# A change to a kernel

A Trainium2 kernel in raw Bass. Each change is traced through the code before it is run; then its result is given, and at the end why.

## The inputs

From the reference program:

~~~python
D_MODEL = 1024
BATCH = 1
SEQ = 256
DEPTH = 1
M_HEADS = 4
M_HEAD_DIM = 128
M_WIDTH = M_HEADS * M_HEAD_DIM
M_CONV = 4
M_CHUNK = 64
A_HEADS = 8
A_HEAD_DIM = 64
A_WIDTH = A_HEADS * A_HEAD_DIM
MOBA_BLOCK = 256
MOBA_TOPK = 3
Q_BLOCK = 64
ROPE_THETA = 10000.0
D_FF = ((8 * D_MODEL + 3 * 256 - 1) // (3 * 256)) * 256
N_MOD = 6
IN_SPLITS = (M_WIDTH, M_WIDTH, M_WIDTH, M_WIDTH, M_HEADS, M_HEADS, A_WIDTH, A_WIDTH, A_WIDTH, D_MODEL, D_MODEL)
D_IN = 4 * M_WIDTH + 2 * M_HEADS + 3 * A_WIDTH + 2 * D_MODEL
F_GATE_OFFSET = 4 * M_WIDTH + M_HEADS
RMS_EPS = 1e-6
POOL_WINDOWS = (2, 4, 8, 16)
N_POOL_GROUPS = len(POOL_WINDOWS)
POOL_GROUP_DIM = D_MODEL // 8
POOL_WIDTH = N_POOL_GROUPS * POOL_GROUP_DIM
SSD_WIDTH = D_MODEL
SSD_HEAD_DIM = 64
SSD_HEADS = SSD_WIDTH // SSD_HEAD_DIM
SSD_GROUPS = 2
HEADS_PER_GROUP = SSD_HEADS // SSD_GROUPS
SSD_STATE = 128
SSD_CONV = 4
SSD_CHUNK = 128
CONV_DIM = SSD_WIDTH + 2 * SSD_GROUPS * SSD_STATE
PEER_HEADS = 8
D_KEY = 256
def setup_inputs(seed=0):
    out = dict(first_inputs(seed))
    for name, value in second_inputs(seed + 1).items():
        if name != "x":
            out[name + "_2"] = value
    return out
def setup_inputs(seed=0):
    import zlib
    import numpy as np
    out = dict(_drawn_inputs(seed))
    spreads = {}
    factors = {'ada_b': 2.704,
     'norm1_g': 8.0,
     'norm2_g': 7.099,
     'conv_b': 64.0,
     'm_norm_g': 8.0,
     'norm_mix_2': 6.003,
     'norm_ffn_2': 22.064,
     'pool_b_2': 8.0,
     'pool_scale_2': 3.61,
     'conv_b_2': 21.836,
     'd_skip_2': 200.0,
     'ssd_norm_2': 36.118,
     'norm_final_2': 25.711}
    for name, (base, spread) in spreads.items():
        noise = np.random.default_rng([zlib.crc32(name.encode()), seed]).standard_normal(out[name].shape)
        drawn = base * np.exp(spread * noise) if base else spread * noise
        out[name] = jnp.asarray(drawn.astype(out[name].dtype))
    for name, factor in factors.items():
        out[name] = (out[name] * factor).astype(out[name].dtype)
    return out
~~~

## The kernel

This version passes the check below. Parts that the changes do not touch are left out, as marked.

~~~python
from contextlib import ExitStack, contextmanager
import concourse.bass as bass
from concourse import mybir
F32 = mybir.dt.float32
F32R = mybir.dt.float32r
I32 = mybir.dt.int32
U32 = mybir.dt.uint32
ALU = mybir.AluOpType
ACT = mybir.ActivationFunctionType
AX = mybir.AxisListType
P = 128
T = 256
NT = T // P
D = 1024
KC = D // P
MH, MD = 4, 128
# ... lines 17 to 27 left out
QH, NK, TOPK = 8, 128, 16
EPS = 1e-6
# ... lines 30 to 52 left out
RING_A = (("tok_v", 4), ("gates", 1), ("mixers", 40), ("ssq2", 1), ("gate", 22),
          ("ssq_both", 1), ("win2_z", 8), ("ssd_decay", 20), ("x_scale", 1), ("ssq_ssd", 1), ("ssq_ffn", 1), ("query", 16),
          ("experts", 128), ("ssq_final", 1))
RING_D = (("ssq1", 1), ("tok_qk", 4), ("qk", 8), ("gate_cols", 1), ("attn_scores", 8), ("m_decay", 4), ("m_scores", 4),
# ... lines 57 to 72 left out
A_AT, D_AT = starts(RING_A), starts(RING_D)
BESIDE_Z = {8: ("qkT", 0), 9: ("qkT", 2), 10: ("qkT", 4), 11: ("qkT", 6), 17: ("probsT", 0), 18: ("probsT", 2),
            19: ("probsT", 4), 20: ("probsT", 6), 21: ("attn", 0), 22: ("attn", 2)}
MIXER_BANKS = {}
# ... lines 77 to 93 left out
    before = {c: c.n for c in per}
# ... lines 95 to 101 left out
class Own:
    def __init__(self, eng, sem):
        self.eng, self.sem, self.count = eng, sem, Count()
    def __call__(self, ins):
        ins.then_inc(self.sem, 1)
        self.count.n += 1
        self.eng.wait_ge(self.sem, self.count.value())
class Fill:
    def __init__(self, pe, psum, ready, drained):
        self.pe, self.psum, self.ready, self.drained, self.count = pe, psum, ready, drained, Count()
    def bank(self):
        n = self.count.n
        self.count.n += 1
        assert n >= BANKS or self.count.loop is None
        if n >= BANKS:
            self.pe.wait_ge(self.drained, self.count.value(BANKS))
        return self.psum[:, n % BANKS, :]
    def full(self, ins):
        ins.then_inc(self.ready, 1)
class Empty:
    def __init__(self, eng, psum, ready, drained):
        self.eng, self.psum, self.ready, self.drained, self.count = eng, psum, ready, drained, Count()
    def bank(self):
        n = self.count.n
        self.count.n += 1
        self.eng.wait_ge(self.ready, self.count.value())
        return self.psum[:, n % BANKS, :]
    def free(self, ins, settle=False):
        ins.then_inc(self.drained, 1)
        if settle:
            self.eng.wait_ge(self.drained, self.count.value())
def two_mixers_program(nc, x, c, c_2, pos, cols_in, bias_tok, pool_w, keys, ada, ada2, gates, tok, feat, proj,
                       wout, gateup, down, dt, win2, wout2, query, expert_down, expert_up, out):
    with ExitStack() as ctx:
# ... lines 136 to 138 left out
        def sem(name):
            if name not in sems:
                sems[name] = ctx.enter_context(nc.semaphore(name))
            return sems[name]
        psA = ctx.enter_context(nc.psum_tensor("psA", [P, BANKS, 512], F32))
# ... lines 144 to 166 left out
        eps = sb("eps", [P, 1])
# ... lines 168 to 187 left out
        ADA_SLOTS = 4
# ... lines 189 to 196 left out
        c_banks = psA[:, 2:4, :].rearrange("p b n -> p (b n)")
# ... lines 198 to 201 left out
        xn = temp(KC, T)
# ... lines 203 to 209 left out
        nd = part(arena, ADA_SLOTS * D + 2 * D, NT * MH, MD + 1)
        TOKS_AT = ADA_SLOTS * D + 2 * D + 2048 + Z_N * T
# ... lines 212 to 214 left out
        yaT = part(arena, TOKS_AT, 4, T)
        ymT = part(arena, TOKS_AT + 1024, MH, T)
        PROBS_AT = TOKS_AT + 2048 + 1024 + NT * MH * (MD + 1) + 2048 + 2048 + 2048
        y_hi, y_lo = split_in("y", PROBS_AT - 2048, 8)
# ... lines 219 to 224 left out
        after = ADA_SLOTS * D + 2 * D
# ... lines 226 to 266 left out
        m_cols = part(small, 0, 2, MH, NT)
# ... lines 268 to 271 left out
        m_stat = part(small, 80, 5, NT * MH)
# ... lines 273 to 310 left out
        def sel(h, heads):
            return ident[0:heads, h:h + 1].broadcast_to([heads, P])
# ... lines 313 to 315 left out
        a_ready, a_drained = sem("a_ready"), sem("a_drained")
        d_ready, d_drained = sem("d_ready"), sem("d_drained")
        block = ctx.enter_context(nc.Block())
        @block.sync
        def _(sp):
# ... lines 321 to 324 left out
            sp.dma_start(c_row[:, 0, :], c.broadcast_to([P, D])).then_inc(sem("c_in"), 16)
            sp.dma_start(bias_rows[0:TOK_BLOCKS, 0:512], bias_tok[:, :]).then_inc(sem("bias_in"), 16)
            units, adas = Count(), Count()
# ... lines 328 to 337 left out
            def load_ada(src):
                n = adas.n
                adas.n += 1
                if n >= ADA_SLOTS:
                    sp.wait_ge(ada_used, adas.value(ADA_SLOTS))
                sp.dma_start(ada_ring[:, n % ADA_SLOTS, :], src).then_inc(ada_full[n % ADA_SLOTS], 16)
            def stream(src, n, beside=None):
                turns, rest = divmod(n, 4)
                with repeat(sp, turns, {units: 4, adas: 4} if beside else {units: 4}) as i:
                    for j in range(4):
                        load(src(i * 4 + j))
                        if beside:
                            load_ada(beside(i * 4 + j))
                for j in range(turns * 4, n):
                    load(src(j))
            tok_chunks = tok.rearrange("(b q) p n -> p b q n", b=TOK_BLOCKS)
            for kc in range(KC):
                load_ada(ada[kc])
                load_ada(ada[KC + kc])
                load(tok_chunks[:, 0:2, kc // 2, kc % 2 * 512:kc % 2 * 512 + 512], 512)
                if kc % 2 == 0:
# ... lines 359 to 366 stand in the diff
                    load_ada(ada[adas.n])
                if u == 12:
# ... lines 369 to 385 stand in the diff
                    if j % 2 == 1:
                        load_ada(ada2[i * 4 + j // 2])
                    if j % 4 == 3:
                        load_ada(ada2[i * 2 + (j // 4 + 20)])
            stream(lambda u: down[u], 8, lambda u: ada[u + 40])
            stream(lambda u: down[u + 8], 8, lambda u: ada2[u + 30])
            for j in range(6):
                load(down[16 + j])
                if j < 2:
                    load_ada(ada2[38 + j])
            load(dt[0])
            stream(lambda u: win2[u], 24)
            sp.wait_ge(d_drained, D_AT["down"] + 4)
# ... lines 399 to 401 left out
            for u in range(16):
                load(query[u])
                if u % 2 == 1:
                    load_ada(ada2[u // 2 + 40])
# ... lines 406 to 412 left out
        def _(pool):
# ... lines 414 to 425 left out
            def lower_weights(n_units):
                for _ in range(2 * n_units):
# ... lines 428 to 450 left out
        def _(act):
            A = Empty(act, psA, a_ready, a_drained)
# ... lines 453 to 458 left out
            nc.scalar.copy(bias_hi[rows, :], bias_rows[rows, 0:512]).then_inc(sem("bias_hi"), 1)
# ... lines 460 to 463 left out
            def split_half():
# ... lines 465 to 471 left out
                nc.scalar.copy(w_hi[:, n % SLOTS * HALF:(n % SLOTS + 1) * HALF],
                               raw[:, n % 8 * HALF:(n % 8 + 1) * HALF]).then_inc(hi_ready, 1)
            def split(n_units=1):
                for _ in range(2 * n_units):
                    split_half()
            def table_of_roots():
                nc.scalar.activation(one_root, eps[:, 0:1], ACT.Sqrt)
# ... lines 479 to 485 left out
            def roots_of(name):
                if name == "ssq_both":
# ... lines 488 to 491 left out
                    nc.scalar.activation(roots[:, 0, :], sums[:, 0, :], ACT.Sqrt,
                                         bias=eps[:, 0:1]).then_inc(sem("x_roots"), 1)
                    nc.scalar.activation(roots[:, 1, :], sums[:, 1, :], ACT.Sqrt,
                                         bias=eps_both).then_inc(sem("roots"), 1)
                else:
                    A.free(nc.scalar.activation(rms[:, :], A.bank()[:, 0:T], ACT.Sqrt, bias=eps[:, 0:1]))
            def norm_modulated(name, sq, shifts, ready=None):
# ... lines 499 to 501 left out
                for j in range(KC):
                    norm_modulated.n += 1
                    act.wait_ge(sem("xn_ready"), norm_modulated.n)
                    nc.scalar.activation(h_hi[:, j, :], sq[:, j, :], ACT.Identity, bias=shifts[:, j:j + 1],
# ... lines 506 to 508 left out
            for k in range(KC // 2):
                act.wait_ge(sem(f"x_in{k // 2}"), 16)
                nc.scalar.activation(xn[:, 2 * k:2 * k + 2, :], xT[:, 2 * k:2 * k + 2, :], ACT.Square,
# ... lines 512 to 514 left out
            def c_to_banks():
                for k in range(2):
                    nc.scalar.copy(c_banks[:, k * 512:(k + 1) * 512],
                                   c_row[:, 0, k * 512:(k + 1) * 512]).then_inc(sem("c_banks"), 1)
            c_to_banks()
            act.wait_ge(d_ready, D_AT["ssq1"] + 1)
            nc.scalar.activation(rms[:, :], psD[:, D_AT["ssq1"] % BANKS, 0:T], ACT.Sqrt,
                                 bias=eps[:, 0:1]).then_inc(d_drained, 1)
            act.wait_ge(sem("angles"), 1)
            nc.scalar.activation(trig[:, 0:2, :, :], trig[:, 0:2, :, :], ACT.Sin).then_inc(sem("trig"), 1)
            def first_h(j):
                act.wait_ge(ada_used, 2 * j + 2)
                nc.scalar.activation(scale_cols[:, 0, j:j + 1], mods[:, 0, KC + j:KC + j + 1], ACT.Identity,
                                     bias=scale_b[:, j:j + 1], scale=col("norm1", j))
                own(nc.scalar.activation(mods[:, 0, j:j + 1], mods[:, 0, j:j + 1], ACT.Identity,
                                         bias=col("ada_b", j), scale=1.0))
                act.wait_ge(sem("x_inverted"), j + 1)
                own(nc.scalar.activation(xn[:, j, :], xn[:, j, :], ACT.Identity, bias=mods[:, 0, j:j + 1],
                                         scale=scale_cols[:, 0, j:j + 1]))
                nc.scalar.copy(h_hi[:, j, :], xn[:, j, :]).then_inc(sem("h_hi"), 1)
# ... lines 535 to 541 left out
            def log1p_exp(k, between=None):
                n = MH if k == 0 else SH
# ... lines 544 to 550 left out
            for t in range(NT):
                A.free(nc.scalar.copy(v_tok[:, t, :], A.bank()))
            split(5)
            for t in range(NT):
                A.free(nc.scalar.copy(v_ext[:, t, :, 0:MD], A.bank().rearrange("p (h d) -> p h d", h=MH)))
            A.count.n += 1
            def qk_bias(j):
                split(1)
                at = D_AT["qk"] + j
                act.wait_ge(d_ready, at + 1)
                b = psD[:, at % BANKS, :]
                nc.scalar.activation(b[:, T:2 * T], b[:, 0:T], ACT.Identity,
                                     bias=col("b_feat", j)).then_inc(sem("qk_biased"), 1)
# ... lines 564 to 569 left out
            nc.scalar.activation(r_e[0:MH, :], r_t[0:MH, :], ACT.Exp, scale=-1.0).then_inc(sem("exp_m"), 1)
            qk_bias(7)
            def m_silu(first):
                for j in range(first, first + 4):
                    act.wait_ge(d_drained, D_AT["qk"] + j + 1)
                    nc.scalar.activation(convT[:, j, :], convT[:, j, :], ACT.Silu,
                                         bias=col("conv_b", j)).then_inc(sem("m_qk"), 1)
            def softmax_exp(first):
                act.wait_ge(sem("nmx"), first // 4 + 1)
                for h in range(first, first + 2):
                    for t in range(NT):
                        p = probs[:, h, 0:P] if t == 0 else probs[:, h, P:3 * P]
                        k = h * NT + t
                        nc.scalar.activation(p, p, ACT.Exp, bias=nmx[:, k:k + 1], scale=AD ** -0.5,
                                             accum_out=sums[:, k:k + 1]).then_inc(sem("exps"), 1)
            def m_decay_exp(first):
                for h in range(first, first + 2):
                    act.wait_ge(sem("m_args"), h + 1)
                    for t in range(NT):
                        a = mw[:, h, 0:T] if t == 0 else mw[:, h, T:3 * P]
                        nc.scalar.activation(a, a, ACT.Exp, bias=m_cols[:, 0, h, t:t + 1]).then_inc(sem("m_w"), 1)
            def z_sigmoid(a, b):
                act.wait_ge(a_drained, MIXER_BANKS["z", b - 1] + 1)
# ... lines 593 to 609 stand in the diff
                                            bias=col("b_feat", u)))
                if u in BESIDE_Z:
                    step, first = BESIDE_Z[u]
                    for j in range(first, first + 2):
                        b = A.bank()
                        if step == "qkT":
                            A.free(nc.scalar.copy(qkT[:, j % 2, j // 2, :], b[:, 0:T]))
# ... lines 617 to 633 stand in the diff
            def upper_m(j):
                act.wait_ge(sem("merged"), j + 1)
                nc.scalar.copy(h_hi[:, j, :], mT[:, j, :]).then_inc(sem("m_hi"), 1)
            for j in range(KC):
                split(1)
                if j >= 1:
# ... lines 640 to 643 left out
            for j in range(KC):
                if j < KC - 1:
                    split(1)
                square(xT[:, :, :], xn, j, 1, (d_drained, D_AT["wout"] + j + 1), "x_squared")
            split(1)
            norm_modulated("ssq2", xn, mods[:, 0, 3 * KC:4 * KC])
            def f_upper(j):
                act.wait_ge(d_drained, j + (D_AT["up"] + 1))
                nc.scalar.copy(f_hi[:, j, :], fT[:, j, :]).then_inc(sem("f_hi"), 1)
            def gate(j):
                split(2)
                A.free(nc.scalar.activation(fT[:, j, :], A.bank()[:, 0:T], ACT.Silu))
# ... lines 656 to 664 left out
            for at, n, src in ((0, T, mask_st[:, :]), (T, P, mask_st[:, 0:P])):
                nc.scalar.copy(mask_r[:, at:at + n], src).then_inc(sem("decay_consts"), 1)
            nc.scalar.copy(ident_r, ident[:, :]).then_inc(sem("decay_consts"), 1)
            for at in (0, P, 2 * P):
                nc.scalar.copy(u_rows[0:LOW_ROWS + SH, at:at + P],
# ... lines 670 to 675 left out
            squares(xT[:, :, :], xn2, lambda k: (d_drained, D_AT["down"] + k + 1))
# ... lines 677 to 683 left out
            def xbc_silu(j):
                act.wait_ge(d_drained, D_AT["xbc"] + j + 1)
                nc.scalar.activation(xbcT[:, j, :], xbcT[:, j, :], ACT.Silu,
                                     bias=col("conv_b2", j)).then_inc(sem("xbc"), 1)
# ... lines 688 to 691 left out
            for at, n in ((0, 0), (T, P)):
                nc.scalar.copy(u_rows[0:SH, at:at + T - n], r_u[0:SH, n:T]).then_inc(sem("u_upper"), 1)
# ... lines 694 to 697 left out
            for j in range(KC):
                if j < KC - 1:
                    split(1)
                A.free(nc.scalar.activation(z2T[:, Z2_Z + j, :], A.bank()[:, 0:T], ACT.Silu))
# ... lines 702 to 704 left out
            act.wait_ge(d_drained, D_AT["dt_cols"] + 1)
            for h in range(SH):
                if h % 2 == 0 and h // 2 < NPOOL:
                    A.free(nc.scalar.copy(z2T[:, Z2_POOL + h // 2, :], A.bank()[:, 0:T]))
                if h >= 4:
                    act.wait_ge(d_ready, D_AT["ssd"] + (h - 4) // 2 + 1)
                b = A.bank()
                nc.scalar.activation(ssd_w[:, h % 4, 0:T], b[:, 0:T], ACT.Exp, bias=s_cols[:, 0, 0, h:h + 1])
                A.free(nc.scalar.activation(ssd_w[:, h % 4, T:3 * P], b[:, T:3 * P], ACT.Exp,
                                            bias=s_cols[:, 0, 1, h:h + 1]))
                if h % 2 == 1 and h // 2 < NPOOL:
                    split(1)
            def upper_mix(j):
                nc.scalar.copy(mix_hi[:, j, :], mixT[:, j, :]).then_inc(sem("mix_hi"), 1)
            def upper_pool():
                for j in range(NPOOL):
                    act.wait_ge(d_drained, D_AT["pool"] + j + 1)
# ... lines 722 to 726 left out
            nc.scalar.activation(rms[:, :], A.bank()[:, 0:T], ACT.Sqrt, bias=eps[:, 0:1]).then_inc(sem("y_roots"), 1)
# ... lines 728 to 735 left out
            squares(xT[:, :, :], xn2, lambda k: (d_drained, D_AT["wout2"] + k + 1))
# ... lines 737 to 739 left out
            for j in range(2 * QH):
                split(1)
                b = A.bank()
                if j >= 4:
                    act.wait_ge(d_ready, D_AT["scores"] + j - 4 + 1)
                A.free(nc.scalar.copy(xn2[:, j % 4, :], b[:, 0:T]))
            act.wait_ge(d_drained, D_AT["scores"] + 2 * QH)
# ... lines 747 to 763 left out
            for j in range(P - LATE + EARLY, P, 2):
                nc.scalar.copy(arena[:, j * T:(j + 2) * T],
                               ones[:, :].unsqueeze(1).broadcast_to([P, 4, P])).then_inc(sem("last_ones"), 1)
# ... lines 767 to 773 left out
            def u_upper(j, slot):
                nc.scalar.copy(u_hi[:, slot, :], U[:, j, :]).then_inc(sem("u_hi"), 1)
# ... lines 776 to 780 left out
            act.wait_ge(a_drained, A_AT["experts"] + P)
# ... lines 782 to 788 left out
            for h in range(2):
                act.wait_ge(sem("y_banks"), 2 * h + 1)
                nc.scalar.copy(y_tok[:, 0, h * HALF:(h + 1) * HALF], psA[:, 2 * h, :]).then_inc(sem("y_first"), 1)
# ... lines 792 to 794 left out
        def _(dve):
            Dr = Empty(dve, psD, d_ready, d_drained)
# ... lines 797 to 799 left out
            V.memset(eps[:, :], EPS).then_inc(sem("eps_set"), 1)
# ... lines 801 to 804 left out
            def ada_block(which, j, c=None):
                n = ada_n.n
                ada_n.n += 1
                s = n % ADA_SLOTS
                at = 16 * (n // ADA_SLOTS + 1)
                dve.wait_ge(ada_full[s], at if ada_n.loop is None else ada_n.loop * 4 + at)
                V.scalar_tensor_tensor(out=ada_ring[:, s, :], in0=ada_ring[:, s, :], scalar=1.0,
                                       in1=c_row[:, which, :] if c is None else c, op0=ALU.mult, op1=ALU.mult,
                                       accum_out=mods[:, which, bass.ds(j, 1)]).then_inc(ada_used, 1)
# ... lines 814 to 834 left out
            def inverse_root(name):
                if name != "ssq_both":
                    dve.wait_ge(*((sem("y_roots"), 1) if name == "ssq_ssd" else (a_drained, A_AT[name] + 1)))
                    own(V.reciprocal(rinv[:, :], rms[:, :]))
# ... lines 839 to 847 left out
            def norm_modulated(name, xn_, gain, shift):
# ... lines 849 to 860 left out
                if name == "ssq_both":
                    dve.sem_inc(a_drained, 1)
# ... lines 863 to 890 left out
            for k in range(2):
                dve.wait_ge(sem("x_squares"), 2 * k + 2)
                own(V.tensor_tensor(xn[:, 4 * k:4 * k + 2, :], xn[:, 4 * k:4 * k + 2, :],
                                    xn[:, 4 * k + 2:4 * k + 4, :], ALU.add))
            own(V.tensor_tensor(xn[:, 0:2, :], xn[:, 0:2, :], xn[:, 4:6, :], ALU.add))
            V.tensor_tensor(xn[:, 0, :], xn[:, 0, :], xn[:, 1, :], ALU.add).then_inc(sem("x_sums"), 1)
            def inverted(j):
                V.tensor_tensor(xn[:, j, :], xT[:, j, :], rinv[:, :], ALU.mult).then_inc(sem("x_inverted"), 1)
            def first_h_lo(j):
                dve.wait_ge(sem("h_hi"), j + 1)
                lower(h_lo[:, j, :], xn[:, j, :], h_hi[:, j, :], "h_lo")
            dve.wait_ge(sem("c_banks"), 2)
            for j in range(KC):
                ada_block(0, j, c_banks)
                if j == 0:
                    dve.wait_ge(d_drained, D_AT["ssq1"] + 1)
                    own(V.reciprocal(rinv[:, :], rms[:, :]))
# ... lines 908 to 910 left out
                ada_block(0, KC + j, c_banks)
# ... lines 912 to 917 left out
            for b in range(2):
                for t in range(NT):
                    bank = Dr.bank()
                    turned = bank.rearrange("p (g d) -> p g d", d=32)
                    dst = toks[:, t, b * 512:(b + 1) * 512]
                    cos, sin = [trig[:, z, t, :].unsqueeze(1).broadcast_to([P, 16, 32]) for z in range(2)]
                    V.tensor_tensor(dst.rearrange("p (g d) -> p g d", d=32), turned, cos, ALU.mult)
                    own(V.tensor_tensor(turned, turned, sin, ALU.mult))
                    d, s = [v.rearrange("p (h z d) -> p z h d", z=2, d=32) for v in (dst, bank)]
# ... lines 927 to 932 stand in the diff
            own(V.tensor_scalar(r_f[0:MH, :], b[32:32 + MH, 0:T], col("b_f", parts=MH), None, ALU.add))
            dve.sem_inc(a_drained, 1)
            def log1p_exp(k, n, beside=None):
                V.scalar_tensor_tensor(out=r_abs[0:n, :], in0=r_f[0:n, :], scalar=-1.0, in1=r_f[0:n, :],
                                       op0=ALU.mult, op1=ALU.max).then_inc(sem("row_abs"), 1)
# ... lines 938 to 944 left out
                own(V.reciprocal(r_abs[0:n, :], r_u[0:n, :]))
# ... lines 946 to 948 left out
            def conv_pair(j, dst, weights, at, biased=None):
# ... lines 950 to 956 left out
                for back in range(CONV):
                    for k in range(2):
                        tap = cols[:, w + (j + k) * CONV + CONV - 1 - back:w + (j + k) * CONV + CONV - back]
                        if back == 0:
                            ins = V.tensor_scalar(dst[:, j + k, :], banks[k], tap, None, ALU.mult)
                        else:
                            dve.wait_ge(own.sem, own.count.value(1 if back < CONV - 1 else 1 - k))
                            ins = V.scalar_tensor_tensor(out=dst[:, j + k, back:T], in0=banks[k][:, 0:T - back],
                                                         scalar=tap, in1=dst[:, j + k, back:T],
                                                         op0=ALU.mult, op1=ALU.add)
                        if back < CONV - 1:
                            ins.then_inc(own.sem, 1)
                            own.count.n += 1
                        else:
                            Dr.free(ins)
            def conv_qk(j):
                conv_pair(j, convT, "conv_w", T, sem("qk_biased"))
            log1p_exp(0, MH, lambda: conv_qk(0))
            conv_qk(2)
            R = slice(0, MH)
# ... lines 977 to 986 left out
            Dr.free(V.tensor_copy(m_cols.rearrange("p k h t -> p k t h"),
                                  b[:, 0:16].rearrange("p (k t h) -> p k t h", k=2, t=NT)), settle=True)
            dve.sem_inc(sem("m_cols"), 1)
            for h in range(AH):
                b = Dr.bank()
                own(V.tensor_tensor_reduce(probs[:, h, 0:P], b[:, 0:P], mask_ts[:, P:T], 1.0, LOWEST,
                                           ALU.add, ALU.max, mx[:, 2 * h:2 * h + 1]))
# ... lines 994 to 1000 stand in the diff
            for h in range(MH):
                b = Dr.bank()
                V.tensor_tensor(mw[:, h, T:3 * P], b[:, P:T], mask_st[:, 0:P], ALU.add)
# ... lines 1004 to 1010 stand in the diff
                for t in range(NT):
                    p = probs[:, h, 0:P] if t == 0 else probs[:, h, P:3 * P]
                    k = h * NT + t
                    V.tensor_scalar(p, p, rsums[:, k:k + 1], None, ALU.mult).then_inc(sem("probs"), 1)
            for h in range(MH):
# ... lines 1016 to 1053 stand in the diff
            dve.wait_ge(sem("sig_ready"), 4)
            dve.wait_ge(sem("c_banks"), 4)
            for j in range(KC):
                Dr.free(V.tensor_tensor(mT[:, j, :], Dr.bank()[:, 0:T], zT[:, Z_GA + j, :], ALU.mult))
                Dr.free(V.tensor_tensor(xn[:, j, :], Dr.bank()[:, 0:T], zT[:, Z_GB + j, :], ALU.mult), settle=True)
# ... lines 1059 to 1066 stand in the diff
            def residual(j, bank, gate_col):
                return V.scalar_tensor_tensor(out=xT[:, j, :], in0=bank, scalar=gate_col[:, j:j + 1],
                                              in1=xT[:, j, :], op0=ALU.mult, op1=ALU.add)
            def residual_all(gate_col):
                for k in range(BANKS):
                    b = Dr.bank()
                    residual(2 * k, b[:, 0:T], gate_col)
                    Dr.free(residual(2 * k + 1, b[:, T:2 * T], gate_col), settle=True)
            def add_square(j):
                dve.wait_ge(sem("x_squared"), j + 1)
                V.tensor_tensor(xn[:, 0, :], xn[:, 0, :], xn[:, j, :], ALU.add).then_inc(sem("x_added"), 1)
                dve.wait_ge(sem("x_added"), j)
            for j in range(KC):
                if j == 6:
                    ada_bias(0, 3, 5, "ada_b", 40)
# ... lines 1082 to 1089 stand in the diff
                    lows.n = 2 * DVE_FIRST
                    dve.wait_ge(lo_ready, lows.n)
                    lower_weights()
            lower_weights()
            norm_modulated("ssq2", xn, scale_cols[:, 1, :], mods[:, 0, 3 * KC:4 * KC])
            both = both_w.rearrange("p k c -> p c k")
            own(V.memset(both[:, 0, :], 1.0))
            own(V.tensor_tensor(both[:, 1, :], col("normf", 0, KC), col("normf", 0, KC), ALU.mult))
            V.tensor_scalar(both[:, 1, :], both[:, 1, :], EPS, None, ALU.add).then_inc(sem("both_w"), 1)
# ... lines 1099 to 1101 left out
            def up_chunk(j, behind=True):
                b = Dr.bank()
                dve.wait_ge(a_drained, j + (A_AT["gate"] + 1))
                Dr.free(V.tensor_tensor(fT[:, j, :], b[:, 0:T], fT[:, j, :], ALU.mult))
# ... lines 1106 to 1108 left out
            for j in range(FC):
                lower_weights()
                if 2 <= j:
                    ada_block(1, j - 2)
                lower_weights()
                up_chunk(j, j > 0)
                if j >= 2 and j % 2 == 1:
                    ada_block(1, j // 2 + 19)
# ... lines 1117 to 1119 left out
            for j in range(20):
                if j < 18:
                    ada_block(*((0, j + 40) if j < 8 else (1, j + 22)))
# ... lines 1123 to 1134 left out
            Dr.free(V.tensor_scalar(r_f[S, :], Dr.bank()[S, 0:T], col("dt_bias", parts=SH), None, ALU.add),
                    settle=True)
# ... lines 1137 to 1155 left out
            own(V.reciprocal(inv_t[:, 0, :], inv_t[:, 1, :]))
            b = Dr.bank()
            V.tensor_scalar(s_cols[:, 0, :, :].rearrange("p t h -> p (t h)"), b[:, 0:2 * SH], -1.0, None, ALU.mult)
            Dr.free(V.tensor_copy(s_cols[:, 1, :, :].rearrange("p t h -> p (t h)"), b[:, 2 * SH:4 * SH]), settle=True)
            for j in range(4):
                t, side = divmod(j, 2)
                heads = slice(side * SH // 2, (side + 1) * SH // 2)
                Dr.free(V.tensor_tensor(
                    xs_tok[:, t, side * 512:(side + 1) * 512].rearrange("p (h d) -> p h d", d=SP),
                    Dr.bank().rearrange("p (h d) -> p h d", d=SP),
                    s_cols[:, 1, t, heads].unsqueeze(2).broadcast_to([P, SH // 2, SP]), ALU.mult))
            for g in range(SG):
                Dr.free(V.tensor_copy(cbT[:, g, :], Dr.bank()[:, 0:3 * P]), settle=True)
            def ssd_weights(j):
                g = j // (KC // SG)
                dve.wait_ge(a_drained, decay_bank(2 * j + 1) + 1)
                w = ssd_w[:, j % 2 * 2:j % 2 * 2 + 2, :]
                V.tensor_tensor(w, w, cbT[:, g, :].unsqueeze(1).broadcast_to([P, 2, 3 * P]),
                                ALU.mult).then_inc(sem("ssd_w"), 1)
            def ssd_out(j):
                Dr.free(V.scalar_tensor_tensor(out=mixT[:, NPOOL + j, :], in0=xbcT[:, j, :], scalar=col("d_skip", j),
                                               in1=Dr.bank()[:, 0:T], op0=ALU.mult, op1=ALU.add), settle=True)
# ... lines 1178 to 1180 left out
            def pool_sums(g):
                if g == 0:
                    dve.wait_ge(a_drained, pool_bank(NPOOL - 1) + 1)
# ... lines 1184 to 1224 left out
            dve.sem_inc(a_drained, 2)
            residual_all(mods[:, 1, 2 * KC:3 * KC])
            norm_modulated("ssq_ffn", xn2, scale_cols[:, 1, :], mods[:, 1, 3 * KC:4 * KC])
            for j in range(2 * QH):
                Dr.free(V.tensor_copy(scores[:, :, j, :], Dr.bank()[:, 0:NT * NK].rearrange("p (t n) -> p t n", t=NT)),
                        settle=j == 2 * QH - 1)
# ... lines 1231 to 1234 left out
            def step(fn):
                for t in range(NT):
                    dve.wait_ge(own.sem, own.count.value(1))
                    dve.sem_inc(sem("top_steps"), 1)
# ... lines 1239 to 1304 left out
            def multiply_late(j):
# ... lines 1306 to 1309 left out
                V.tensor_tensor(U[:, j, :], b[:, T:2 * T], U[:, j, :], ALU.mult).then_inc(a_drained, 1)
                dve.wait_ge(a_drained, late_n.value() + (A_AT["experts"] + P - LATE))
            one_hots(0)
            dve.wait_ge(a_drained, A_AT["experts"] + P - LATE)
# ... lines 1314 to 1353 left out
        def _(pe):
            A = Fill(pe, psA, a_ready, a_drained)
            Dr = Fill(pe, psD, d_ready, d_drained)
# ... lines 1357 to 1365 left out
            def begun(ins):
                if halves.n > 1:
                    ins.then_inc(half_used, 1)
# ... lines 1369 to 1462 left out
            def tok_bank(R, block):
                b = R.bank()
                rows = slice(0, TOK_BLOCKS)
                for part_ in (bias_hi, bias_lo):
                    mm(b, block_r[rows, block:block + 1].broadcast_to([TOK_BLOCKS, P]), part_[rows, :],
# ... lines 1468 to 1471 left out
            banks = [[tok_bank(A, 2) for _ in range(NT)]]
            banks = [[tok_bank(Dr, 0) for _ in range(NT)], [tok_bank(Dr, 1)]] + banks
            pe.wait_ge(sem("x_sums"), 1)
            Dr.full(mm(ssq_bank[:, 0:T], ones[:, :], xn[:, 0, :], start=True, stop=True))
# ... lines 1476 to 1488 left out
            banks.append([tok_bank(A, 3) for _ in range(NT)])
# ... lines 1490 to 1492 left out
            columns(Dr, 2 * MH, h_parts, ends=False)
            def gate_cols():
                pe.wait_ge(sem("exp_m"), 1)
                b = Dr.bank()
                for k, src in ((0, r_i), (1, r_e)):
                    for t in range(NT):
                        at = (k * NT + t) * MH
                        last = nc.tensor.transpose(b[:, at:at + MH], src[0:MH, t * P:(t + 1) * P],
                                                   ident[0:MH, 0:MH])
                Dr.full(last)
            def turn_qk(j):
                pe.wait_ge(d_drained, D_AT["tok_qk"] + 2 * NT)
# ... lines 1505 to 1510 left out
            def attn_scores(h):
                pe.wait_ge(a_drained, MIXER_BANKS["qkT", 2 * (h // 2) + 1] + 1)
# ... lines 1513 to 1517 left out
            def m_decay(h):
                pe.wait_ge(sem("neg_m"), 1)
                b = Dr.bank()
                Dr.full(mm(b[:, 0:T], sel(h, MH), r_f[0:MH, :], start=True, stop=True))
            def m_scores(h):
                pe.wait_ge(sem("m_qk"), 2 * MH)
                q, k = convT[:, h, :], convT[:, MH + h, :]
# ... lines 1525 to 1533 left out
            def attn_out(pr):
                b = A.bank()
                for z in range(2):
                    h = 2 * pr + z
                    pe.wait_ge(a_drained, MIXER_BANKS["probsT", h] + 1)
# ... lines 1539 to 1544 left out
            def m_out(h):
                pe.wait_ge(d_drained, D_AT["m_scores"] + h + 1)
                pe.wait_ge(a_drained, A_AT["tok_v"] + 2 * NT)
                b = Dr.bank()
                mm(b[:, 0:MD + 1], mw[:, h, 0:P], v_ext[:, 0, h, :], start=True, stop=True)
                mm(b[:, MD + 1:2 * (MD + 1)], mw[:, h, P:T], v_ext[:, 0, h, :], start=True, stop=False)
                Dr.full(mm(b[:, MD + 1:2 * (MD + 1)], mw[:, h, T:3 * P], v_ext[:, 1, h, :], start=False, stop=True))
            def turn_y(h):
                pe.wait_ge(sem("m_normed"), 1)
                b = Dr.bank()
                for t in range(NT):
                    last = nc.tensor.transpose(b[:, t * P:(t + 1) * P], nd[:, 2 * h + t, 0:MD], ident[:, :])
                Dr.full(last)
# ... lines 1558 to 1564 stand in the diff
                    gate_cols()
                if u in BESIDE_Z:
                    step, first = BESIDE_Z[u]
                    for j in range(2):
                        in_ring_a[step](first + j)
                if u in in_ring_d:
# ... lines 1571 to 1574 left out
            with repeat(pe, 2, {halves: 8, Dr.count: 8}):
                for _ in range(8):
                    b = Dr.bank()
                    y = [part_[:, _ % 2 * 4:_ % 2 * 4 + 4, :] for part_ in (y_hi, y_lo)]
                    ready = (lambda k: (sem("y_lo"), 4 + k + 1)) if _ == 0 else None
# ... lines 1580 to 1584 left out
            mm(b[:, 0:T], ones[:, :], xn[:, 0, :], start=True, stop=False)
            pe.wait_ge(sem("x_squared"), KC)
            A.full(mm(b[:, 0:T], ones[:, :], xn[:, KC - 1, :], start=False, stop=True))
# ... lines 1588 to 1624 left out
            def ssd_decay(h):
                b = A.bank()
                rows = slice(0, LOW_ROWS + SH)
                mm(b[:, 0:3 * P], picks_r[rows, h:h + 1].broadcast_to([LOW_ROWS + SH, P]), u_rows[rows, :],
# ... lines 1629 to 1669 left out
            def key_scores(j):
                pe.wait_ge(a_drained, A_AT["query"] + j + 1)
# ... lines 1672 to 1712 left out
            pe.wait_ge(a_drained, A_AT["experts"] + P)
# ... lines 1714 to 1816 left out
~~~

## The check

Each version is built for the chip and then run in the instruction-level simulator with its race detector on. The run must end, and the outputs must be finite and agree with the reference within bounds. A version can fail by a data race, a semaphore race, a deadlock, NaN or inf, wrong values, a read of memory that it has not written, or a refusal by the build. The simulator fills memory that was never written with NaN and refuses most reads of bytes that still belong to an earlier tile.

## Change 1, to the kernel above

~~~diff
--- before.py
+++ after.py
@@ -359,8 +359,10 @@
                     load(tok[8 + kc // 2])
             for q in range(4):
                 load(tok[12 + q])
+                if q >= 1:
+                    load_ada(ada[adas.n])
             load(gates[0])
-            ada_behind = {4: 1, 5: 1, 6: 1, 7: 1, 14: 1, 15: 1, 17: 1, 18: 1, 20: 1, 22: 1}
+            ada_behind = (4, 5, 6, 7, 11, 12, 16, 17, 18, 19, 20, 22, 24, 25, 26)
             for u in range(Z_N):
                 load(feat[u])
                 if u in ada_behind:
@@ -369,17 +371,14 @@
                     sp.dma_start(c_row[:, 1, :], c_2.broadcast_to([P, D])).then_inc(sem("c_in"), 16)
             for u in range(8):
                 load(proj[u])
-                if u >= 6:
+                if u >= 4:
                     load_ada(ada[adas.n])
             for u in range(8):
                 load(wout[u])
-                for _ in range(1 if u < 4 else 2 if u >= 5 else 0):
+                if 2 <= u < 4:
                     load_ada(ada[adas.n])
             for u in range(4):
                 load(gateup[u])
-                if u == 0:
-                    load_ada(ada[adas.n])
-                    load_ada(ada[adas.n])
             for i in range(5):
                 for j in range(8):
                     load(gateup[i * 8 + (j + 4)])
@@ -593,17 +592,19 @@
                 nc.scalar.activation(zT[:, a:b, :], zT[:, a:b, :], ACT.Sigmoid).then_inc(sem("sig_ready"), 1)
             def m_root():
                 act.wait_ge(sem("m_ms"), 1)
-                nc.scalar.activation(m_stat[:, 3, :], m_stat[:, 2, :], ACT.Sqrt, bias=eps[:, 0:1],
+                nc.scalar.activation(m_stat[:, 3, :], m_stat[:, 2, :], ACT.Sqrt,
                                      scale=1.0 / MD).then_inc(sem("m_rms"), 1)
-            def upper_y(j):
-                nc.scalar.copy(y_hi[:, j, :], ymT[:, j, :] if j < MH else yaT[:, j - MH, :]).then_inc(sem("y_hi"), 1)
+            def upper_ym():
+                for j in range(MH):
+                    act.wait_ge(d_drained, D_AT["ymT"] + j + 1)
+                    nc.scalar.copy(y_hi[:, j, :], ymT[:, j, :]).then_inc(sem("y_hi"), 1)
             def last_silus():
                 m_silu(4)
                 silu_c(1)
             beside = {10: lambda: m_silu(0), 11: last_silus, 12: lambda: softmax_exp(0),
                       13: lambda: softmax_exp(2), 14: lambda: softmax_exp(4), 15: lambda: softmax_exp(6),
                       16: lambda: m_decay_exp(0), 17: lambda: m_decay_exp(2), 19: lambda: z_sigmoid(Z_MO, 14),
-                      20: lambda: z_sigmoid(14, 20), 23: m_root, 25: lambda: z_sigmoid(20, 25)}
+                      20: lambda: z_sigmoid(14, 20), 21: m_root, 25: lambda: z_sigmoid(20, 25), 26: upper_ym}
             for u in range(8, Z_N):
                 split_half()
                 A.free(nc.scalar.activation(zT[:, u, :], A.bank()[:, 0:T], ACT.Identity,
@@ -617,17 +618,11 @@
                         elif step == "probsT":
                             A.free(nc.scalar.copy(probsT[:, j, :], b[:, 0:3 * P]))
                         else:
+                            nc.scalar.copy(y_hi[:, MH + j, :], b[:, 0:T])
                             A.free(nc.scalar.copy(yaT[:, j, :], b[:, 0:T]))
                 if u in beside:
                     beside[u]()
-                if u == 24:
-                    act.wait_ge(a_drained, MIXER_BANKS["attn", 3] + 1)
-                    for j in range(4):
-                        upper_y(MH + j)
                 split_half()
-            for j in range(MH):
-                act.wait_ge(d_drained, D_AT["ymT"] + j + 1)
-                upper_y(j)
             z_sigmoid(25, Z_N)
             c_to_banks()
             next_stage()
@@ -927,6 +922,8 @@
                     own(V.tensor_tensor(d[:, 0, :, :], d[:, 0, :, :], s[:, 1, :, :], ALU.subtract))
                     Dr.free(V.tensor_tensor(d[:, 1, :, :], d[:, 1, :, :], s[:, 0, :, :], ALU.add), settle=True)
             own(V.memset(r_s[0:SH, :], 0.0))
+            for j in range(3):
+                ada_block(0, 2 * KC + j)
             dve.wait_ge(a_ready, A_AT["gates"] + 1)
             b = psA[:, A_AT["gates"] % BANKS, :]
             own(V.tensor_scalar(r_i[0:MH, :], b[0:MH, 0:T], col("b_i", parts=MH), None, ALU.add))
@@ -994,7 +991,7 @@
                 Dr.free(V.tensor_tensor_reduce(probs[:, h, P:3 * P], b[:, P:3 * P], mask_ts[:, :], 1.0, LOWEST,
                                                ALU.add, ALU.max, mx[:, 2 * h + 1:2 * h + 2]), settle=True)
                 if h % 2 == 1:
-                    ada_block(0, h // 2 + 16)
+                    ada_block(0, h // 2 + 19)
                 if h % 4 == 3:
                     V.tensor_scalar(nmx[:, 2 * h - 6:2 * h + 2], mx[:, 2 * h - 6:2 * h + 2], -(AD ** -0.5), None,
                                     ALU.mult).then_inc(sem("nmx"), 1)
@@ -1004,7 +1001,7 @@
                 Dr.free(V.tensor_tensor(mw[:, h, 0:T], b[:, 0:T], mask_st[:, :], ALU.add), settle=True)
                 dve.sem_inc(sem("m_args"), 1)
                 if h % 2 == 1:
-                    ada_block(0, h // 2 + 20)
+                    ada_block(0, h // 2 + 23)
             dve.wait_ge(sem("exps"), AH * NT)
             own(V.reciprocal(rsums, sums))
             for h in range(AH):
@@ -1016,38 +1013,49 @@
                 dve.wait_ge(sem("m_w"), 2 * h + 2)
                 Dr.free(V.scalar_tensor_tensor(out=mw[:, h, :], in0=Dr.bank()[:, 0:3 * P], scalar=MD ** -0.5,
                                                in1=mw[:, h, :], op0=ALU.mult, op1=ALU.mult))
+            for j in range(2):
+                ada_block(0, 25 + j)
             for h in range(MH):
-                Dr.free(V.tensor_copy(nd[:, 2 * h:2 * h + 2, :],
-                                      Dr.bank()[:, 0:2 * (MD + 1)].rearrange("p (t d) -> p t d", t=NT)), settle=True)
+                b = Dr.bank()[:, 0:2 * (MD + 1)].rearrange("p (t d) -> p t d", t=NT)
+                own(V.tensor_copy(nd[:, 2 * h:2 * h + 2, :], b))
+                for t in range(NT):
+                    ins = V.tensor_tensor_reduce(xn[:, 0, t * MD:(t + 1) * MD], b[:, t, 0:MD], nd[:, 2 * h + t, 0:MD],
+                                                 1.0, 0.0, ALU.mult, ALU.add, m_stat[:, 2, 2 * h + t:2 * h + t + 1])
+                    if t == 0:
+                        own(ins)
+                Dr.free(ins, settle=True)
+                if h == 1:
+                    for j in range(2):
+                        ada_block(0, 27 + j)
             den = nd[:, :, MD:MD + 1].rearrange("p a b -> p (a b)")
             own(V.scalar_tensor_tensor(out=m_stat[:, 0, :], in0=den, scalar=-1.0, in1=den,
                                        op0=ALU.mult, op1=ALU.max))
             own(V.tensor_tensor(m_stat[:, 0, :], m_stat[:, 0, :], m_cols[:, 1, :, :].rearrange("p h t -> p (h t)"),
                                 ALU.max))
-            own(V.reciprocal(m_stat[:, 1, :], m_stat[:, 0, :]))
-            own(V.tensor_tensor(nd[:, :, 0:MD], nd[:, :, 0:MD],
-                                m_stat[:, 1, :].unsqueeze(2).broadcast_to([P, NT * MH, MD]), ALU.mult))
-            for k in range(NT * MH):
-                own(V.tensor_tensor_reduce(xn[:, 0, 0:MD], nd[:, k, 0:MD], nd[:, k, 0:MD], 1.0, 0.0,
-                                           ALU.mult, ALU.add, m_stat[:, 2, k:k + 1]))
-            dve.sem_inc(sem("m_ms"), 1)
+            own(V.scalar_tensor_tensor(out=m_stat[:, 1, :], in0=m_stat[:, 0, :], scalar=EPS * MD, in1=m_stat[:, 0, :],
+                                       op0=ALU.mult, op1=ALU.mult))
+            V.scalar_tensor_tensor(out=m_stat[:, 2, :], in0=m_stat[:, 1, :], scalar=1e-36, in1=m_stat[:, 2, :],
+                                   op0=ALU.max, op1=ALU.add).then_inc(sem("m_ms"), 1)
+            ada_block(0, 29)
             dve.wait_ge(sem("m_rms"), 1)
             own(V.reciprocal(m_stat[:, 4, :], m_stat[:, 3, :]))
             V.tensor_tensor(nd[:, :, 0:MD], nd[:, :, 0:MD],
                             m_stat[:, 4, :].unsqueeze(2).broadcast_to([P, NT * MH, MD]),
                             ALU.mult).then_inc(sem("m_normed"), 1)
-            def lower_y(n, j):
-                dve.wait_ge(sem("y_hi"), n + 1)
+            def lower_y(j):
                 lower(y_lo[:, j, :], ymT[:, j, :] if j < MH else yaT[:, j - MH, :], y_hi[:, j, :], "y_lo")
             for j in range(MH):
-                lower_y(j, MH + j)
+                dve.wait_ge(a_drained, MIXER_BANKS["attn", j] + 1)
+                lower_y(MH + j)
+            ada_block(0, 30)
             dve.wait_ge(sem("sig_ready"), 1)
             for h in range(MH):
                 Dr.free(V.scalar_tensor_tensor(out=ymT[:, h, :], in0=Dr.bank()[:, 0:T], scalar=col("m_norm", h),
                                                in1=zT[:, Z_MO + h, :], op0=ALU.mult, op1=ALU.mult))
             dve.wait_ge(d_drained, D_AT["ymT"] + MH)
             for j in range(MH):
-                lower_y(MH + j, j)
+                dve.wait_ge(sem("y_hi"), j + 1)
+                lower_y(j)
             def lower_m(j):
                 dve.wait_ge(sem("m_hi"), j + 1)
                 lower(h_lo[:, j, :], mT[:, j, :], h_hi[:, j, :], "m_lo")
@@ -1059,8 +1067,8 @@
                 V.tensor_tensor(mT[:, j, :], mT[:, j, :], xn[:, j, :], ALU.add).then_inc(sem("merged"), 1)
                 if j >= 2:
                     lower_m(j - 2)
-                if 1 <= j < 7:
-                    ada_block(0, j + 21, c_banks)
+                if 1 <= j < 4:
+                    ada_block(0, j + 30, c_banks)
             lower_m(KC - 2)
             lower_m(KC - 1)
             ada_bias(0, 2, 3, "ada_b", 24)
@@ -1082,8 +1090,7 @@
                     gains(0, 1, 4, "norm2")
                 Dr.free(residual(j, Dr.bank()[:, 0:T], mods[:, 0, 2 * KC:3 * KC]), settle=True)
                 if j < 6:
-                    ada_block(0, 2 * j + 28, c_banks)
-                    ada_block(0, 2 * j + 29, c_banks)
+                    ada_block(0, j + 34, c_banks)
                 if j >= 2:
                     add_square(j - 1)
                 if j == KC - 2:
@@ -1558,7 +1565,7 @@
             in_ring_a = {"qkT": turn_qk, "probsT": turn_probs, "attn": attn_out}
             in_ring_d = {9: (attn_scores, 0), 10: (attn_scores, 2), 11: (attn_scores, 4), 12: (attn_scores, 6),
                          13: (m_decay, 0), 14: (m_decay, 2), 16: (m_scores, 0), 17: (m_scores, 2),
-                         19: (m_out, 0), 20: (m_out, 2), 25: (turn_y, 0), 26: (turn_y, 2)}
+                         19: (m_out, 0), 20: (m_out, 2), 23: (turn_y, 0), 24: (turn_y, 2)}
             for u in range(8, Z_N):
                 unit(A, h_parts)
                 if u == 8:
~~~

### Trace

1. Hunks in order.
- SP `tok`/`feat`: three `load_ada` after `tok[13..15]`; `ada_behind` becomes a 15-entry tuple.
- SP `proj`, `wout`, `gateup`: `load_ada` after `proj[4..7]` and `wout[2..3]`, none with `gateup[0]`.
- ACT: `m_root` loses its bias and moves from u=23 to u=21; `upper_y` becomes `upper_ym` at u=26.
- ACT: `y_hi[MH+j]` is copied from the attn bank beside `yaT`; the block at u=24 and the tail go.
- DVE: `ada_block` indices are redistributed.
- DVE: `m_out` evacuation also forms squares in `xn[:, 0, :]` and `m_stat[:, 2]`; the norm algebra changes; `lower_y` waits change.
- PE: `turn_y` moves from u=25, 26 to u=23, 24.

2. Ada loads. The kc loop issues 16, so `adas.n` is 16. q=1..3 loads 16, 17, 18. The "mixers" ring of 40 is 20 beside banks plus Z_N-8 units, so Z_N=28 and all 15 tuple entries occur, loading 19..33. `proj[4..7]` loads 34..37 and `wout[2..3]` loads 38, 39: 40 in total. The old count was 16+10+2+10+2=40, so the following `ada2` loads keep their slots.

3. Ada consumption must have the same order. After the first 16, DVE takes 16..18; `h // 2 + 19` at h=1,3,5,7 gives 19..22; `h // 2 + 23` at h=1,3 gives 23, 24; then 25, 26; 27, 28 at h=1; 29; 30; `j + 30` for j=1..3 gives 31..33; `j + 34` for j=0..5 gives 34..39. The sequence agrees. `ada_bias(0, 2, 3, ...)` follows 16..23, and at j=6 `ada_bias(0, 3, 5, ...)` follows 39.

4. Operands of the added blocks. Blocks up to 30 use `c_row[:, 0, :]`. Is it still live? ACT reads that row again in the second `c_to_banks()` after the z loop, and the u=12 DMA writes row 1 only. Blocks 31..39 use `c_banks` after `dve.wait_ge(sem("c_banks"), 4)`. Closed.

5. Can SP deadlock on `ada_used`? Load n needs block n-4 consumed, and later weight loads queue behind it.
- First: ada16 needs block 12. Blocks 16..18 follow the `tok_qk` banks, whose weights were loaded in the kc loop, and need only `tok[13..15]` loaded.
- ada22 after `feat[7]` needs block 18, which precedes the gates work.
- ada23 after `feat[11]` needs block 19: `attn_scores` at u=9.
- ada27 after `feat[18]` needs 23 (u=13), and ada28 after `feat[19]` needs 24 (u=14).
- ada29 after `feat[20]` needs 25, after the `m_scores` drains of u=17 and ACT's `m_decay_exp(2)` at u=17.

6. Take the last item: could ACT at u=17 need `feat[21]` split first? The raw ring holds `n % 8` halves, four units. In the `wout` loop ACT splits only for j<7 yet waits for `wout` j=7, so it runs at least one unit ahead there. One unit ahead here means the first half of `feat[18]` before `beside[17]`; even three units ahead reach only `feat[20]`, already loaded. The initial split counts are partly left out, so the lead is not exact, but the printed lines show no cycle.

7. Remaining stalls. ada30 needs 26; ada31 after `feat[24]` and ada32 after `feat[25]` need 27, 28 (`m_out` at u=19); ada33 after `feat[26]` needs 29, after `m_out` at u=20. ada34 needs 30; ada35..37 after `proj[5..7]` need 31..33, at merge j=1..3, needing projections up to unit 3. ada38 after `wout[2]` needs 34 (residual 0), ada39 needs 35 (residual 1). ada40 after `gateup[5]` needs 36 (residual 2). Each needs weights issued earlier. Closed.

8. `m_out` evacuation. `own(V.tensor_copy(nd...))` waits before the reduce reads `nd`. The reduce has one PSUM input `b` and one SBUF input; the Trainium skill's PSUM page allows VectorE at most one PSUM tensor input. t=0 is owned and t=1 carries `Dr.free(..., settle=True)`, so its bank is released after the last read and `m_stat` is settled. The `xn[:, 0, :]` halves are disjoint per t and rewritten only after the settle; the merge overwrites them later.

9. Algebra. With d in `m_stat[:, 0]` and S the sum of num squared, old output is (num/d)/sqrt(S/(MD d²)+EPS)=num/sqrt((S+EPS·MD·d²)/MD). New `m_stat[:, 1]` is EPS·MD·d²; `m_stat[:, 2]` is max of that and 1e-36, plus S; Sqrt has scale 1/MD; `m_stat[:, 4]` is the reciprocal multiplying raw `nd`. For positive d the forms agree apart from the floor. Sqrt without bias is also used in `table_of_roots`. An extremely large d would overflow on squaring, but no printed value suggests that.

10. `m_root` at u=21 and `turn_y` at u=23. `m_ms` needs `m_out` from u=20, with blocks 25..28 available. `turn_y(0)` waits for `m_normed`, which needs `m_rms` from u=21 and block 29, whose load follows `feat[20]`. `upper_ym` at u=26 waits for `ymT`, which needs `turn_y` from u=23, 24, `sig_ready` 1 from u=19 and block 30, loaded after `feat[22]`. No cycle. Ring D order stays `m_out`, `turn_y`, projections.

11. `y_hi` attention half. ACT issues the `y_hi[MH+j]` copy without an increment, then `A.free(copy(yaT))`. Does DVE's `a_drained` wait cover the first copy? The skill calls ScalarE a strict FIFO and engine increments completion-attached; `ssd_w` is handed over in the same form of two ACT writes and one increment. Both copies precede DVE's lower, which waits for `MIXER_BANKS["attn", j] + 1`.

12. `y_hi` now counts four, and DVE waits 1..4 for the m half. `y_lo` still gets the attention half first (1..4), then m (5..8), matching PE's `4 + k + 1`. That wait implies `y_hi`, because each lower reads its hi part.

13. Aliasing. `y_hi` starts at `PROBS_AT - 2048`, and its upper half is now written from u=21, with `y_lo` possibly while the u=22 `attn_out` runs. What lay underneath? For `convT`, `qkT` or `mw`, PE's reads (u≤20) precede `attn_out(0)`; matmuls complete in order and ACT waits on `a_ready`, so those are ordered. `probs` was read by the transposes at u≤20, likewise ordered. `probsT` would be exposed, as later `attn_out` pairs read it. Its placement is left out; no printed line puts it under `y`, and three 2048-word areas precede `PROBS_AT` while `probsT` is 3072 words. Not a finding.

14. Weighing. Load and consume orders agree, the stalls have earlier sources, and the algebra is equivalent. The riskiest new access is the early write of `y_hi[:, MH + j, :]`; its handover closes at `dve.wait_ge(a_drained, MIXER_BANKS["attn", j] + 1)`, with hidden aliasing of `probsT` as the residual risk (a race), then an unseen split lead (a deadlock). The forecast is a pass.

Verdict before the run: it passes the check (chance of passing: 77 in 100).

### Result

The version passed the check.

## Why change 1 passed

A near version deadlocked:

~~~text
DeadlockException: Deadlock detected!
simulate(): machine quiescent with 13 timeline(s) still parked — deadlock:
  Core 0: ACT waits for SP, SP waits for DVE, DVE waits for ACT.
  The program has branches, so an instruction said to be still to come may never run.
  Core 0: ACT is stuck at I-1602 (TensorCopy, kernel.py:471): raw_full1 (Sem101) is 208 and must be >= 224. SP I-260 (DMACopy, kernel.py:337) would add 16, but comes 1 instruction after I-258, where SP is stuck; 24 more instructions would add to it.
[cut]
~~~

From that version to this one:

~~~diff
--- before.py
+++ after.py
@@ -372,9 +372,9 @@
             for u in range(8):
                 load(proj[u])
-                if u >= 3:
+                if u >= 4:
                     load_ada(ada[adas.n])
             for u in range(8):
                 load(wout[u])
-                if u == 0:
+                if 2 <= u < 4:
                     load_ada(ada[adas.n])
             for u in range(4):
~~~

The deciding place is where SP issues ada loads 38 and 39. Load n must wait for block n-4, and weights queued behind it cannot be issued. Loads 34 to 37 follow `proj[4]` to `proj[7]` and need blocks 30 to 33; block 33 comes at merge j=3, before any `wout` weight is needed. Load 38 needs block 34, which follows residual j=0 and therefore needs `wout[0]`. `if 2 <= u < 4:` puts that load after `wout[2]`, and load 39, needing block 35 of residual j=1, after `wout[3]`.

The near version used `if u >= 3:`, so `proj[3]` to `proj[7]` carried loads 34 to 38. Load 38 stood before `wout[0]`, while block 34 stood behind it: a cycle. The message agrees: SP waits for DVE, and ACT waits for `raw_full1` to go from 208 to 224, a load just after the stuck SP instruction. Counting 8+4+4+1+28+8 = 53 earlier weight loads, `wout[0]` is likely number 53, the fourteenth on slot 1 of four. DVE waiting for ACT is likely `lower_m` on `m_hi`; the message does not name that pair. The rule comes from the code: `sp.wait_ge(ada_used, adas.value(ADA_SLOTS))`.

The trace in hindsight. The forecast was right. Step 7 decided it: it paired load 38 after `wout[2]` with block 34 at residual 0, and loads 35 to 37 with merge j=1 to 3, exactly the place where the near version deadlocked. Step 6 rested on a split lead whose lines are partly left out, and step 13 on the unprinted placement of `probsT`. The pass settles both doubts for the simulator: no cycle and no reported race. Neither was shown by the printed lines alone, and nothing about the chip follows.

To carry over. When loads of a small ring are moved within one in-order issuing queue, find for each load the consumer that frees its slot, and check that this consumer needs no weight queued behind the load.
